# A change to a kernel

A Trainium2 kernel in Tile. Each change is traced through the code before it is run; then its result is given, and at the end why.

## The inputs

From the reference program:

~~~python
D_MODEL = 1024
BATCH = 1
SEQ = 2048
DEPTH = 1
CHUNK = 64
N_META = 16
D_MIX = D_MODEL
HEAD_DIM = 64
LRU_WIDTH = D_MIX // 4
LRU_HEADS = LRU_WIDTH // HEAD_DIM
CONV_A = 4
LRU_C = 8.0
FOX_WIDTH = D_MIX // 2
FOX_HEADS = FOX_WIDTH // HEAD_DIM
Q_BLOCK = 128
RWKV_WIDTH = D_MIX - LRU_WIDTH - FOX_WIDTH
RWKV_HEADS = RWKV_WIDTH // HEAD_DIM
W_RANK = 64
A_RANK = 64
G_RANK = 128
V_RANK = 32
GN_EPS = 64e-5
A_COLS = 2 * LRU_WIDTH
B_COLS = 3 * FOX_WIDTH + FOX_HEADS
C_COLS = 3 * RWKV_WIDTH + W_RANK + A_RANK + G_RANK
D_IN = A_COLS + B_COLS + C_COLS
C_SPLITS = (RWKV_WIDTH, 2 * RWKV_WIDTH, 3 * RWKV_WIDTH, 3 * RWKV_WIDTH + W_RANK, 3 * RWKV_WIDTH + W_RANK + A_RANK)
D_FF = 2816
CONV_F = 3
EPS = 1e-6
kernel_name = "hybrid_lru_fox_rwkv7_stream_block"
~~~

The reference program's inputs, by name, type and shape:

~~~text
x: float32 [1, 2048, 1024]
meta_tokens: float32 [16, 1024]
norm_mix_pre: float32 [1, 1024]
norm_mix_post: float32 [1, 1024]
norm_ffn_pre: float32 [1, 1024]
norm_ffn_post: float32 [1, 1024]
w_in: float32 [1, 1024, 3080]
w_out: float32 [1, 1024, 1024]
lru_conv_w: float32 [1, 4, 256]
lru_conv_b: float32 [1, 256]
lru_gate_a_w: float32 [1, 4, 64, 64]
lru_gate_a_b: float32 [1, 256]
lru_gate_x_w: float32 [1, 4, 64, 64]
lru_gate_x_b: float32 [1, 256]
lru_lambda: float32 [1, 256]
fox_f_bias: float32 [1, 8]
rwkv_mu: float32 [1, 1024]
rwkv_w0: float32 [1, 256]
rwkv_w_up: float32 [1, 64, 256]
rwkv_a0: float32 [1, 256]
rwkv_a_up: float32 [1, 64, 256]
rwkv_g_up: float32 [1, 128, 256]
rwkv_v0: float32 [0, 256]
rwkv_v_down: float32 [0, 256, 32]
rwkv_v_up: float32 [0, 32, 256]
rwkv_k_k: float32 [1, 256]
rwkv_k_a: float32 [1, 256]
rwkv_r_k: float32 [1, 4, 64]
rwkv_ln_w: float32 [1, 256]
rwkv_ln_b: float32 [1, 256]
ffn_up: float32 [1, 1024, 5632]
ffn_conv: float32 [1, 3, 5632]
ffn_down: float32 [1, 2816, 1024]
~~~

## The kernel

This version passes the check below. Parts that the changes do not touch are left out, as marked.

~~~python
from contextlib import ExitStack, nullcontext
import concourse.bass as bass
import concourse.tile as tile
from concourse import mybir
from concourse.masks import make_identity
from concourse._compat import with_exitstack
F32 = mybir.dt.float32
F32R = mybir.dt.float32r
BF16 = mybir.dt.bfloat16
I32 = mybir.dt.int32
AF = mybir.ActivationFunctionType
ALU = mybir.AluOpType
AX = mybir.AxisListType
PSUM = bass.MemoryType.PSUM
DRAM = bass.MemoryType.DRAM
P = 128
D = 1024
KD = D // P
META = 16
SEQ = 2048
T = SEQ + META
EPS = 1e-6
PAD = 64
A_ROWS = 512
C_ROWS = 1024
FF = 2816
NFF = FF // P
class Core:
    def __init__(self, tc, ctx):
# ... lines 30 to 34 left out
        self.const = ctx.enter_context(tc.tile_pool(name="const", bufs=1))
        self.ident = self.const.tile([P, P], F32, name="ident")
        make_identity(nc, self.ident[:])
        self.flip = 0
        self.root = self.apart = False
        self.turns = 0
    def n(self, s):
        self.uid += 1
        return f"{s}_{self.uid}"
    def evac(self, out, src):
        self.flip ^= 1
        if self.flip:
            self.acted = self.nc.scalar.activation(out, src, AF.Copy)
        else:
            self.nc.vector.tensor_copy(out, src)
# ... lines 50 to 55 left out
def rsqrt(nc, y, x, t):
    stt = nc.vector.scalar_tensor_tensor
    nc.vector.tensor_scalar(y.bitcast(I32), x.bitcast(I32), -0.5, RSQRT_SEED, op0=ALU.mult, op1=ALU.add)
    for _ in range(3):
# ... lines 60 to 62 left out
def rstd_from(nc, v, ss, width, apart=False):
# ... lines 64 to 68 left out
    for _ in range(3):
# ... lines 70 to 81 left out
    nc.vector.reciprocal(y, y)
    return y
def rstd_of(core, v, src, width, junk):
    ss = v[:, 4:5]
    if core.root:
        half = width // 2
        sums = ss, v[:, 5:6]
        for i, acc in enumerate(sums):
            cs = slice(half * i, half * i + half)
            core.nc.scalar.activation(junk[:, cs], src[:, cs], AF.Square, accum_out=acc)
# ... lines 92 to 107 stand in the diff
        ps = psum.tile([P, 4, P], F32, tag="mm", name=core.n("pst"))
        for k in range(4):
            nc.tensor.transpose(
                ps[:, k, :rows], xt[:rows, (k0 + k) * P : (k0 + k + 1) * P], core.ident[:rows, :rows]
            )
        ks = slice(k0, k0 + 4)
        for hi, lo, c, r0, n in pieces:
            ds_, ss_ = slice(c, c + n), slice(r0, r0 + n)
            nc.scalar.activation(hi[:, ks, ds_], ps[:, :, ss_], AF.Copy)
            nc.vector.tensor_tensor(lo[:, ks, ds_], ps[:, :, ss_], hi[:, ks, ds_], op=ALU.subtract)
def split_load(core, pool, raws, src, shape, tag):
    hi = pool.tile(shape, F32R, tag=tag + "h", name=core.n(tag + "h"))
    lo = pool.tile(shape, F32R, tag=tag + "l", name=core.n(tag + "l"))
    load_parts(core, raws, src, hi[:], lo[:])
    return hi, lo
def load_parts(core, raws, src, hi, lo):
    pool, tag, bufs = raws
    raw = pool.tile(list(hi.shape), F32, tag=tag, name=core.n("raw"), bufs=bufs)
    core.loaded = core.nc.sync.dma_start(raw[:], src)
    core.rounded = core.nc.scalar.activation(hi, raw[:], AF.Copy)
    core.nc.vector.tensor_tensor(lo, raw[:], hi, op=ALU.subtract)
def mm3(nc, out, ah, al, bh, bl, first, last, more=False):
    nc.tensor.matmul(out, ah, bh, start=first, stop=False, skip_group_check=more)
    nc.tensor.matmul(out, ah, bl, start=False, stop=False, skip_group_check=more)
    nc.tensor.matmul(out, al, bh, start=False, stop=last, skip_group_check=more)
def w_in_tokens(part):
# ... lines 134 to 140 stand in the diff
        n = sum(r for _, r in tl)
# ... lines 142 to 153 stand in the diff
def w_in_weights(core, pools, w_in, c0, scr, part):
    if part == 0:
        src = w_in[:, c0 : c0 + P].rearrange("(k p) c -> p k c", p=P)
        pair = split_load(core, pools["w"], (pools["nt"], "nt_x", None), src, [P, KD, P], "w")
    else:
        core.turns += part == 2
        pl, tags = (pools["nt"], ("nt_x", "nt_x")) if core.turns % 4 > 1 else (pools["w"], ("wh", "wl"))
        pair = [pl.tile([P, KD, P], F32R, tag=tag, name=core.n(s)) for s, tag in zip(("wh", "wl"), tags)]
    for t, kept in zip(pair, w_in_kept(scr, c0)):
        t = t[:].rearrange("p k c -> p (k c)").bitcast(F32)
        core.loaded = core.nc.sync.dma_start(*((kept, t) if part == 0 else (t, kept)))
    return pair
def w_in_step(core, pools, psum, weights, block, kind, c0, scr):
    nc = core.nc
    wh, wl = weights
    st = pools["st"]
    t0, n, tl, hi, lo = block
    ps = psum.tile([P, 512], F32, tag="mm", name=core.n("psp"))
    for k in range(KD):
        mm3(nc, ps[:, :n], wh[:, k], wl[:, k], hi[:, k], lo[:, k], k == 0, k == KD - 1)
    if kind in ("q", "k"):
        sc = 0.125 if kind == "q" else 1.0
        r0 = c0 - (512 if kind == "q" else 1024)
        oh = st.tile([P, 400], F32R, tag="sth", name=core.n("sth"))
        ol = st.tile([P, 400], F32R, tag="stl", name=core.n("stl"))
        core.acted = nc.scalar.activation(oh[:, :n], ps[:, :n], AF.Copy, scale=sc)
        nc.vector.scalar_tensor_tensor(ol[:, :n], ps[:, :n], sc, oh[:, :n], op0=ALU.mult, op1=ALU.subtract)
        nc.sync.dma_start(scr[kind + "h"][r0 : r0 + P, t0 : t0 + n], oh[:, :n].bitcast(F32))
        nc.sync.dma_start(scr[kind + "l"][r0 : r0 + P, t0 : t0 + n], ol[:, :n].bitcast(F32))
        return
    o = st.tile([P, 400], F32, tag="sth", name=core.n("stp"))
    core.evac(o[:, :n], ps[:, :n])
    if kind != "v":
        r0 = c0 if kind == "a" else c0 - 2056 + A_ROWS
        nc.sync.dma_start(scr["p"][r0 : r0 + P, PAD + t0 : PAD + t0 + n], o[:, :n])
        return
    def turn():
        r0 = c0 - 1536
        pt = psum.tile([P, 4, P], F32, tag="mm", name=core.n("psv"))
        for i, (s, rows) in enumerate(tl):
            nc.tensor.transpose(pt[:rows, i], o[:, s - t0 : s - t0 + rows], core.ident[:])
        ot = st.tile([P, 4, P], F32, tag="stv", name=core.n("stv"))
        i0 = 0
        if tl[0][1] < P:
            s, rows = tl[0]
            core.evac(ot[:rows, 0], pt[:rows, 0])
            nc.sync.dma_start(scr["v"][s : s + rows, r0 : r0 + P], ot[:rows, 0])
            i0 = 1
        m = len(tl)
        core.evac(ot[:, i0:m], pt[:, i0:m])
        s = tl[i0][0]
        nc.sync.dma_start(
            scr["v"][s : s + P * (m - i0), r0 : r0 + P].rearrange("(j p) c -> p j c", p=P), ot[:, i0:m]
        )
    return turn
def w_in_gate(core, pools, psum, w_in, blocks, scr, part):
    nc = core.nc
    c0 = 2048
    w = pools["w"].tile([P, KD, P], F32R, tag="wh", name=core.n("fw"))
    flat, kept = w[:].rearrange("p k c -> p (k c)").bitcast(F32), w_in_kept(scr, 3 * D)[0]
    if part == 0:
        raw = pools["st"].tile([P, KD, 8], F32, tag="stv", name=core.n("fraw"))
        nc.sync.dma_start(raw[:], w_in[:, c0 : c0 + 8].rearrange("(k p) c -> p k c", p=P))
        nc.vector.memset(w[:].bitcast(F32), 0.0)
        nc.scalar.activation(w[:, :, 0:8], raw[:], AF.Copy)
        nc.vector.tensor_tensor(w[:, :, 32:40], raw[:], w[:, :, 0:8], op=ALU.subtract)
        nc.sync.dma_start(kept, flat)
    else:
        nc.sync.dma_start(flat, kept)
    for t0, n, tl, hi, lo in blocks:
        ps = psum.tile([P, 512], F32, tag="mm", name=core.n("psf"))
        for k in range(KD):
            nc.tensor.matmul(ps[:, :n], w[:, k], hi[:, k], start=k == 0, stop=False)
            nc.tensor.matmul(ps[:, :n], w[:, k], lo[:, k], start=False, stop=k == KD - 1)
        a = pools["st"].tile([8, 400], F32, tag="sth", name=core.n("fa"))
        nc.scalar.activation(a[:, :n], ps[32:40, :n], AF.Copy)
# ... lines 230 to 239 stand in the diff
    def step(*args):
        after = w_in_step(core, pools, psum, *args, scr)
# ... lines 242 to 248 stand in the diff
            yield block is blocks[-1]
    last = [(w_in_weights(core, pools, w_in, c0, scr, part), kind, c0) for kind, c0 in units[-2:]]
    for block in blocks:
        for w, kind, c0 in last:
            step(w, block, kind, c0)
            yield kind == "q" and c0 == last[-1][2]
def scratch(tc, ctx, core):
    dr = ctx.enter_context(tc.tile_pool(name="scr", bufs=1, space=DRAM))
    scr = {
        "p": dr.tile([A_ROWS + C_ROWS, PAD + T], F32, name="scr_p"),
        "v": dr.tile([T, 512], F32, name="scr_v"),
        "f": dr.tile([8, T], F32, name="scr_f"),
        "ch": dr.tile([8, T], F32, name="scr_ch"),
        "cl": dr.tile([8, T], F32, name="scr_cl"),
        "den": dr.tile([8, T], F32, name="scr_den"),
        "rden": dr.tile([8, T], F32, name="scr_rden"),
        "mix": dr.tile([D, T], F32, name="scr_mix"),
        "h": dr.tile([T, D], F32, name="scr_h"),
        "ff": dr.tile([FF, SEQ], F32, name="scr_ff"),
# ... lines 268 to 273 stand in the diff
    for s in ("qh", "ql", "kh", "kl"):
        scr[s] = dr.tile([512, T], F32, name="scr_" + s)
    return scr
NH = 8
NKT = 17
NEG = -1e30
KHALF = META + 8 * P
MAX_CUTS = [0, 400, 912, 1424, 1936, 2064]
def attn_consts(core):
    nc = core.nc
    c = core.const
    core.future = c.tile([META, META], F32, name="future")
    core.futureb, core.identb = (c.tile([P, P], BF16, name=s) for s in ("futureb", "identb"))
# ... lines 287 to 291 left out
    nc.vector.tensor_copy(core.identb[:], core.ident[:])
    core.ones_row = c.tile([1, P], F32, name="ones_row")
    nc.vector.memset(core.ones_row[:], 1.0)
    core.ccol = c.tile([P, NKT, NH], F32, name="ccol")
    nc.vector.memset(core.ccol[:], 0.0)
    core.cref = c.tile([P, NKT, NH], F32, name="cref")
    core.ncref = c.tile([1, NKT, NH], F32, name="ncref")
    core.ctail = c.tile([NH, META], F32, name="ctail")
    nc.vector.memset(core.ctail[:], 0.0)
    core.ones_col = c.tile([P, 1], F32R, name="ones_col")
    nc.vector.memset(core.ones_col[:].bitcast(F32), 1.0)
    core.ones_64 = c.tile([META, 64], F32, name="ones_64")
    nc.vector.memset(core.ones_64[:], 1.0)
    core.ones_8 = c.tile([NH, 1], F32, name="ones_8")
    nc.vector.memset(core.ones_8[:], 1.0)
def gate_block(core, R, f_bias, scr, tl):
    nc = core.nc
    t0, n = tl[0][0], sum(r for _, r in tl)
    if t0 == 0:
        core.fb = core.const.tile([NH, 1], F32, name="fb")
# ... lines 312 to 321 left out
    nc.vector.tensor_tensor(x, x, a, op=ALU.subtract)
# ... lines 323 to 332 left out
    nc.scalar.activation(ch, c, AF.Copy, scale=-1.0)
    nc.vector.scalar_tensor_tensor(cl, c, -1.0, ch, op0=ALU.mult, op1=ALU.subtract)
# ... lines 335 to 337 left out
    ps = R.pe()
    for i in range(full):
        nc.tensor.transpose(ps[:, NH * i : NH * i + NH], call[:, P * i : P * i + P], core.ident[:NH, :NH])
    js = slice(j0, j0 + full)
    nc.vector.tensor_copy(core.ccol[:, js].rearrange("p j h -> p (j h)"), ps[:, : NH * full])
    if t0 + n == T:
        ps = R.pe()
        nc.tensor.transpose(ps[:META, :NH], call[:, P * full :], core.ident[:NH, :NH])
        nc.vector.tensor_copy(core.ccol[:META, NKT - 1], ps[:META, :NH])
        js = slice(j0, j0 + full + 1)
    ps = R.pe()
# ... lines 349 to 353 left out
    nc.scalar.activation(core.ncref[:, js].rearrange("p j h -> p (j h)"), ps[0:1, :w], AF.Copy, scale=-1.0)
class Attn:
    ONES = 1
    def __init__(self, core, pool, psum, more, scr):
        self.core, self.pool, self.psum, self.more, self.scr = core, pool, psum, more, scr
# ... lines 359 to 364 left out
        for i in range(self.AHEAD + 1):
# ... lines 366 to 381 left out
    def fixed(self, q, k, ones):
        if q is not None:
# ... lines 384 to 386 left out
        if k is not None:
            self.nc.gpsimd.memset(k[64:128].bitcast(F32), 0.0)
            self.nc.gpsimd.memset(k[64 : 64 + ones].bitcast(F32), 1.0)
    def next(self, s):
        self.turn[s] = (self.turn[s] + 1) % len(self.ring[s])
        return self.ring[s][self.turn[s]]
    def t(self, shape, tag, dt=F32, bufs=2):
        return self.pool.tile(shape, dt, tag=tag, name=self.core.n(tag), bufs=bufs)
    def ps(self, tag, bufs):
        return self.psum.tile([P, 512], F32, tag=tag, name=self.core.n(tag), bufs=bufs)
# ... lines 397 to 401 left out
    def keys(self, h, nt):
        nc, scr = self.nc, self.scr
        n = META + P * (nt - 1)
        r = slice(64 * h, 64 * h + 64)
# ... lines 406 to 410 left out
        else:
            (k1, v1), k2 = self.next("k"), self.next("k2")
# ... lines 413 to 427 left out
        nc, core, scr = self.nc, self.core, self.scr
        k1, k2, v1 = keys
        r = slice(64 * h, 64 * h + 64)
        t0, n, ref = META + 512 * b, 512, 4 * b
# ... lines 432 to 443 left out
        for i, (qo, rows, prior) in enumerate(qt):
# ... lines 445 to 460 left out
        ps = self.mx()
# ... lines 462 to 475 left out
    def meta(self, pool):
        nc, core, scr = self.nc, self.core, self.scr
# ... lines 478 to 485 left out
        for t, r0, src in ((k2, 0, "kh"), (q3, 0, "qh"), (k1, 0, "kh"), (k1, 64, "kl"), (q1, 0, "qh"), (q1, 64, "qh"), (q2, 0, "ql")):
# ... lines 487 to 493 left out
        ps = eight(self.mx(), META)
# ... lines 495 to 507 left out
        ps = self.mx()
# ... lines 509 to 511 left out
        ps = eight(self.mx(), META)
# ... lines 513 to 534 left out
    def pieces(b):
        ends = [META + P * (4 * b + i + 1) for i in range(4)]
        return sum(sum(a < e for a in MAX_CUTS[:-1]) for e in ends)
    def weights(self, h, b, keys, queries, fill):
        nc, core, scr = self.nc, self.core, self.scr
        k1, k2, v1 = keys
        q1, q2, bias = queries
        t0, n = META + 512 * b, 512
# ... lines 543 to 549 left out
        def group_scores(group):
            nonlocal done
            out = []
            for jj in range(0, len(group), 2):
# ... lines 554 to 557 left out
                for j, rows, c0, mw, mo in group[jj : jj + 2]:
                    w, ks = n - c0, P * j
# ... lines 560 to 573 left out
        def group_values(group, ps_, start, end):
# ... lines 575 to 578 left out
            for i, ((p, _), (j, rows, c0, mw, mo)) in enumerate(zip(ps_, group)):
                at = 64 * (i % 2)
                with core.tc.issue_after(self.scored.ins):
                    mm = nc.tensor.matmul(
# ... lines 583 to 669 left out
    AHEAD = 2
# ... lines 671 to 690 left out
        for i, step in enumerate(ready):
# ... lines 692 to 695 left out
        for _ in self.beside:
# ... lines 697 to 699 left out
def columns(core, pool, psum, vecs, name, out=None):
# ... lines 701 to 704 left out
    at = 0
    rows = pool.tile([P, P], F32, tag="colrows", name=core.n("rows"))
# ... lines 707 to 730 left out
def rwkv_consts(core, pool, psum, w):
# ... lines 732 to 762 left out
    ps = psum.tile([P, 512], F32, tag="ae", bufs=1, name=core.n("psspr"))
# ... lines 764 to 795 left out
    k["st"] = c.tile([P, 5, 2, 64], F32, name="rstate")
# ... lines 797 to 803 left out
class Rwkv:
# ... lines 805 to 810 left out
        self.core, self.pool, self.dpool, self.psum, self.epsum = core, pool, dpool, psum, epsum
        self.scr, self.k = scr, k
# ... lines 813 to 816 left out
    def ps(self):
        return self.psum.tile([P, 512], F32, tag="at", name=self.core.n("rps"), bufs=2)
    def pe(self):
        return self.epsum.tile([P, 512], F32, tag="ae", name=self.core.n("eps"), bufs=1)
    def raw(self, row, c0, c1):
        raw = self.t([P, 2, 260], "raw", bufs=2)[:, :, : c1 - c0]
        self.nc.sync.dma_start(raw, self.scr["p"][row : row + 2 * P, c0:c1].rearrange("(p r) t -> r p t", p=2))
        return raw
    def mixed(self, row, col, c0, n, outs):
        nc, k = self.nc, self.k
        raw = self.raw(C0R + row, c0 - 1, c0 + n)
# ... lines 828 to 832 left out
    def block(self, b):
# ... lines 834 to 836 left out
        c0 = PAD + self.start(b)
# ... lines 838 to 854 left out
        for rows, s, out in ((slice(0, 64), "w0_h", sig), (slice(64, 128), "a0_h", av)):
# ... lines 856 to 865 left out
        ps = self.pe()
# ... lines 867 to 884 left out
        ps = both(self.pe())
# ... lines 886 to 905 left out
        ps = self.pe()[:, : 2 * n]
# ... lines 907 to 910 left out
    def chunks(self, b, nch, sg, rav, bk, wc, bon):
        nc, k, core = self.nc, self.k, self.core
# ... lines 913 to 918 left out
        for c0 in range(0, m2, 4):
# ... lines 920 to 977 left out
        xt, xr, u1, x1 = (xu[0:64, i] for i in range(4))
# ... lines 979 to 1046 left out
        gt, rp = self.t([P, m2, CH], "gt"), rav[:, :, 0]
# ... lines 1048 to 1060 left out
        st = k["st"]
        nc.vector.tensor_copy(st[:, 0], st[:, 4])
        gain = self.ps().rearrange("p (c a t) -> p c a t", a=2, t=64)
# ... lines 1064 to 1087 left out
        on = og[:R_, 0:4].rearrange("p j t -> p (j t)")[:, : 256 * ntl].rearrange("p (q a t) -> p q a t", a=2, t=P)
        fo = og[:, 8:12].rearrange("p j t -> p (j t)")[:, : 2 * CH * nch].rearrange("p (a t) -> p a t", a=2)
        sm = self.t([P, 4, ntl * 2, 2], "gsm")
        mean, ss, r1, t0 = (sm[:R_, i] for i in range(4))
# ... lines 1092 to 1141 left out
        t0 = self.start(b) + a
# ... lines 1143 to 1186 left out
def lru_block(core, R, scr, k, b):
    nc = core.nc
    t0 = max(0, Rwkv.start(b))
    n = min(T, Rwkv.start(b + 1)) - t0
    c0 = PAD + t0
    tt = nc.vector.tensor_tensor
    stt = nc.vector.scalar_tensor_tensor
    def tl(s):
        return R.t([P, 256], s, bufs=2 if s == "lu" else 1)[:, :n]
    def raw(row, a):
# ... lines 1197 to 1206 left out
        ps = R.pe()
# ... lines 1208 to 1236 left out
class Banks:
    def __init__(self, core, pools):
        self.core, self.pools, self.wide, self.turn = core, pools, False, -1
    def next(self):
        if not self.wide:
            pool, tag, n = self.pools[-2]
        else:
            self.turn += 1
            ring = [p for p in self.pools for _ in range(p[2])]
            pool, tag, n = ring[self.turn % len(ring)]
        return pool.tile([P, 512], F32, tag=tag, name=self.core.n("pswo"), bufs=n)
def w_out_split(core, pool, w_out, scr):
    for k in range(KD):
        raw = pool.tile([P, D], F32, tag="nt_x", name=core.n("raw"))
# ... lines 1251 to 1253 left out
        hi, lo = (pool.tile([P, D], F32R, tag="nt_x", name=core.n("wo")) for _ in range(2))
# ... lines 1255 to 1261 left out
def w_out_load(core, pool, scr):
    nc = core.nc
    wh = pool.tile([P, KD, D], F32R, tag="woh", name="woh", bufs=1)
    wl = pool.tile([P, KD, D], F32R, tag="wol", name="wol", bufs=1)
# ... lines 1266 to 1269 left out
def w_out_tile(core, pool, psum, scr, w, x, meta, gain, s, rows, v, after=()):
    nc = core.nc
    wh, wl = w
# ... lines 1273 to 1276 left out
        for ins in after:
            order.enter_context(core.tc.issue_after(ins.ins))
        load_parts(core, (pool, "wr", 1), mixed, mh[:, :, :rows], ml[:, :, :rows])
    xt = pool.tile([P, D], F32, tag="wx", name=core.n("wx"))
# ... lines 1281 to 1283 left out
        ps = psum.next()
# ... lines 1285 to 1288 left out
    junk = pool.tile([P, D], BF16, tag="jk", name=core.n("jk"), bufs=1)
# ... lines 1290 to 1307 left out
        core.finished = nc.vector.tensor_tensor(x[:rows, cs], x[:rows, cs], y, op=ALU.add)
# ... lines 1309 to 1313 left out
        nc.scalar.activation(junk, y, AF.Square, accum_out=acc)
# ... lines 1315 to 1325 left out
HK = KD // 2
SUPERS = 3
# ... lines 1328 to 1332 left out
def ffn_fetch(core, pool, scr, s, rows):
    xt = pool.tile([P, D], F32, tag="nt_x", name=core.n("xt"))
    t0 = s + META - HALO
    core.nc.sync.dma_start(xt[:rows], scr["h"][t0 : t0 + rows, :])
    return xt
def ffn_norm(core, psum, xt, s, rows, rs, gain, quarters, sup, after=nullcontext):
# ... lines 1339 to 1341 left out
    for half in range(2):
        ps = psum.tile([P, 4, P], F32, tag="mm", name=core.n("pst"))
        for k in range(HK):
            k0 = P * (HK * half + k)
# ... lines 1346 to 1360 left out
def ffn_sums(core, q, after=nullcontext):
# ... lines 1362 to 1367 left out
def split(core, hi, lo, src, eng=None):
    core.nc.scalar.activation(hi, src, AF.Copy)
    (eng or core.nc.vector).tensor_tensor(lo, src, hi, op=ALU.subtract)
def ffn_operand(core, pools, q, i):
    core.slot = (getattr(core, "slot", -1) + 1) % len(pools)
# ... lines 1373 to 1407 left out
class UpWeights:
    def __init__(self, core, raws, ring, w_up, scr, j, sup):
        self.core, self.raws, self.ring, self.w_up, self.scr, self.j = core, raws, ring, w_up, scr, j
        self.own = sup == 0 and j not in EARLY
        self.raw = {s: self.load(s) for s in ("g0", "v0", "v1", "g1")} if self.own else {}
    def new(self):
        return self.raws.tile([P, HK, P], F32, tag="uq", name=self.core.n("uq"))
    def load(self, s):
        raw, j = self.new(), self.j
        if s in SUMS:
            src = self.kept(s)
        else:
            r0, c0 = 512 * int(s[1]), FF * (s[0] == "v") + P * j
            src = self.w_up[r0 : r0 + 512, c0 : c0 + P].rearrange("(k p) c -> p k c", p=P)
# ... lines 1422 to 1426 left out
    def operand(self, i):
        core, s = self.core, OPERANDS[i][0]
        if not self.own:
            raw = self.load(s)
        elif s in SUMS:
            x, y, op = SUM_OF[s]
            raw = self.raw[s] = self.raw["v0"] if s == "s3" else self.new()
            core.nc.gpsimd.tensor_tensor(raw[:], self.raw[x][:], self.raw[y][:], op=op)
            core.nc.sync.dma_start(self.kept(s), raw[:])
        else:
            raw = self.raw[s]
# ... lines 1438 to 1454 left out
def ffn_up(core, raws, ring, pool, banks, w_up, cw, scr, between, tokens):
# ... lines 1456 to 1458 left out
    units = [(sup, j) for sup in range(SUPERS) for j in range(NFF)]
    ahead = UpWeights(core, raws, ring, w_up, scr, 0, 0)
    ws, xs, own = [], [], ahead
# ... lines 1462 to 1468 left out
        core.taken = nc.scalar.activation(y[:, :n], src[:, 2 : n + 2], AF.Copy, scale=cw[:, 88 + cc : 89 + cc])
# ... lines 1470 to 1477 left out
        core.pooled = nc.gpsimd.tensor_tensor(v[:, :n], g[:, :n], v[:, :n], op=ALU.mult)
        nc.sync.dma_start(scr["ff"][P * j : P * j + P, b0 : b0 + n], v[:, :n])
    for at, (sup, j) in enumerate(units):
# ... lines 1481 to 1485 left out
        if more:
            ahead = UpWeights(core, raws, ring, w_up, scr, *units[at + 1][::-1])
        ws_next, bank = [], {}
        turn ^= 1
        for i, (name, (_, _, at_)) in enumerate(PRODUCTS.items()):
            w, x = ws[i], xs[i]
            first = at_ not in bank
# ... lines 1493 to 1527 left out
            else:
                src = ps
                if not more:
                    src = s("ga")
                    nc.scalar.activation(src, ps, AF.Copy)
                va = conv(src, 1, j, n[0])
                ending(ga, va, j, b0[0], n[0])
        ws = ws_next
DOWN_PRODUCTS = {
# ... lines 1537 to 1544 left out
def down_operands(core, raw, slot, w_down, scr, k, some=range(len(DOWN_PRODUCTS))):
    out, of = [], list(DOWN_PRODUCTS.values())
    for i in some:
        s, t = of[i][1], raw()
        if s in DOWN_SUMS:
            a = 512 * DOWN_SUMS.index(s)
            src = scr["ds"][k, :, a : a + 512]
        else:
            r0, c0 = P * (2 * k + int(s[1])), 512 * (s[0] == "r")
            src = w_down[r0 : r0 + P, c0 : c0 + 512]
        core.nc.sync.dma_start(t, src)
# ... lines 1556 to 1559 left out
class Down:
    def __init__(self, core, spool, fpool, rpool, epool, psum, scr, gain, out):
        self.core, self.spool, self.fpool, self.rpool, self.epool, self.psum = core, spool, fpool, rpool, epool, psum
        self.scr, self.gain, self.out = scr, gain, out
    def side(self, k, pair):
        core, nc = self.core, self.core.nc
        u = self.fpool.tile([P, 8, P], F32, tag="u", name=core.n("u"))
        src = self.scr["ff"][2 * P * k : 2 * P * (k + 1), 2 * P * pair : 2 * P * (pair + 1)]
        self.loaded = nc.sync.dma_start(
            u[:, 0:4].rearrange("p (j i) t -> p j (i t)", j=2), src.rearrange("(j p) t -> p j t", p=P)
        )
        if k == DOWN_PAIRS:
            fo = self.fpool.tile([P, 2, 4, P], F32R, tag="fo", name=core.n("fo"))
            split(core, fo[:, 0], fo[:, 1], u[:, 0:4])
            return {s: (fo[:, 0, i], fo[:, 1, i]) for i, s in enumerate(("b0", "a0", "b1", "a1"))}
# ... lines 1575 to 1577 left out
        tt(s2, s1, a0, op=ALU.subtract)
        tt(s3, a0, b0, op=ALU.subtract)
        tt(s4, a1, s2, op=ALU.subtract)
        fo = self.fpool.tile([P, 2, 7, P], F32R, tag="fo", name=core.n("fo"))
        split(core, fo[:, 0], fo[:, 1], u[:, 1:8])
        return {s: (fo[:, 0, i], fo[:, 1, i]) for i, s in enumerate(DOWN_SIDE)}
    def bank(self):
        return self.psum.tile([P, 512], F32, tag="dn", name=self.core.n("psd"))
    def pair(self, pair, ks, weights, ahead, rest=None, stored=False, following=None):
        core, nc = self.core, self.core.nc
        tt = nc.vector.tensor_tensor
        ps = {s: self.bank() for s in DOWN_PRODUCTS}
        if rest:
            ps["rb"] = self.bank()
        def products(k, side, some):
            for (name, (s, _)), wk in list(zip(DOWN_PRODUCTS.items(), weights(k)))[some]:
                last = k == ks[-1] and not (rest and name in ("p2", "p3", "p4"))
                mm3(nc, ps[name][:], *side[s], wk[:, 0], wk[:, 1], k == ks[0], last, stored)
        kept = []
        for i, k in enumerate(ks):
            side = self.side(k, pair)
            weights(k)
            ahead(i)
            products(k, side, slice(0, 4))
            kept.append((k, side, slice(4, None)))
            while kept and not (rest and following is None and k == ks[-2]):
                products(*kept.pop(0))
            if stored and i == DOWN_STORED:
                for name, half in zip(("p4", "rb", "p2", "p3"), self.parts):
                    if name == "rb":
                        nc.scalar.activation(ps[name][:], half[:], AF.Copy)
                    else:
                        tt(ps[name][:], ps[name][:], half[:], op=ALU.add)
            if following is not None and k == ks[-DOWN_FETCH]:
                with core.tc.issue_after(self.loaded.ins):
                    self.parts = self.fetch(following)
        if rest:
            side = self.side(DOWN_PAIRS, pair)
            for name, s, c in (("p4", "b", 0), ("rb", "b", 512), ("p2", "a", 0), ("p3", "a", 512)):
                for i in range(2):
                    wh, wl = (rest[i][:, j, c : c + 512] for j in range(2))
                    mm3(nc, ps[name][:], *side[f"{s}{i}"], wh, wl, not stored and name == "rb" and i == 0, i == 1, stored)
# ... lines 1620 to 1623 left out
        nc.scalar.activation(la, ps["p1"][:], AF.Copy)
        nc.scalar.activation(rb, ps["p5"][:], AF.Copy)
        nc.scalar.activation(lb, ps["p7"][:], AF.Copy)
# ... lines 1627 to 1635 left out
    def fetch(self, pair):
        out = []
        for i, c in ((0, 0), (0, 512), (1, 0), (1, 512)):
            t0 = P * (2 * pair + i)
            t = self.rpool.tile([P, 512], F32, tag="dq", name=self.core.n("pt"))
            self.core.nc.sync.dma_start(t[:], self.scr["part"][t0 : t0 + P, c : c + 512])
            out.append(t)
        return out
    def rows(self, pair):
        out = []
        for i in range(2):
            t0 = META + P * (2 * pair + i)
            t = self.spool.tile([P, D], F32, tag="hx", name=self.core.n("hx"))
# ... lines 1649 to 1651 left out
    def first(self, pair, ks, weights, ahead):
        nc = self.core.nc
        for i, halves in zip((1, 0), self.pair(pair, ks, weights, ahead)):
            t0 = P * (2 * pair + i)
            for c, y in enumerate(halves):
                nc.sync.dma_start(self.scr["part"][t0 : t0 + P, 512 * c : 512 * c + 512], y)
    def second(self, pair, ks, weights, ahead, rest, stored, following):
        core, nc = self.core, self.core.nc
        a, b, junk = self.pair(pair, ks, weights, ahead, rest, stored, following)
        with core.tc.issue_after(self.loaded.ins):
            hx = self.rows(pair)
        for i, halves in ((0, b), (1, a)):
            t0 = P * (2 * pair + i)
            for c, done in enumerate(add_scaled(core, self.spool, halves, self.gain, hx[i], junk)):
                if following is None:
                    nc.sync.dma_start(self.out[t0 : t0 + P, 512 * c : 512 * c + 512], done)
# ... lines 1668 to 1673 stand in the diff
HELD = 7, 8
class Beside:
    def __init__(self, pace):
        self.pace, self.due, self.gens = pace, 0.0, []
    def add(self, gen):
        self.gens.append(gen)
    def step(self):
        while self.gens:
            try:
                next(self.gens[0])
                return True
            except StopIteration:
                self.gens.pop(0)
        return False
    def advance(self):
        self.due += self.pace if self.gens else 0.0
        while self.due >= 1.0:
            self.due -= 1.0
            if not self.step():
                break
    def finish(self):
        while self.step():
            pass
def recurrences(core, R, lk, f_bias, scr, blocks, part):
    for blk in blocks:
        gate_block(core, R, f_bias, scr, blk[2])
        yield
    for b in ((0, 1, 2), (3, 4, 5), (6, 7, 8))[part]:
        gen = R.block(b)
        while next(gen) != R.SOLVED:
            yield
        yield from R.ending
        R.ending = gen
        yield from lru_block(core, R, scr, lk, b)
_INS = [
    "x", "meta_tokens", "norm_mix_pre", "norm_mix_post", "norm_ffn_pre", "norm_ffn_post", "w_in", "w_out",
# ... lines 1710 to 1713 left out
_OUTS = [((1, SEQ, D), "float32")]
@with_exitstack
def hybrid_block_kernel(ctx: ExitStack, tc: tile.TileContext, args, out):
    a = {s: v[0] if s != "meta_tokens" else v for s, v in args.items()}
    nc = tc.nc
    core = Core(tc, ctx)
    scr = scratch(tc, ctx, core)
    x, meta = a["x"], a["meta_tokens"]
    out = out[0]
    base = core.const
    def run(gen):
        for _ in gen:
            pass
    def pool(es, name, bufs, **kw):
        return es.enter_context(tc.tile_pool(name=name, bufs=bufs, **kw))
    right = {"side": "right"}
    early = {"reuse_waits": "tile"}
    def spread(pl, vec, name):
        t = pl.tile([P, D], F32, tag=name, name=name)
        nc.sync.dma_start(t[:], vec.rearrange("(o n) -> o n", o=1).broadcast_to([P, D]))
# ... lines 1734 to 1736 left out
    with ExitStack() as p1:
        core.const = pool(p1, "const1", 1)
        dp = pool(p1, "dp", 2, space=DRAM)
        rec = ExitStack()
        ps_rw = pool(rec, "ps_rw", 2, space=PSUM, **right)
        ps_ae = pool(rec, "ps_ae", 1, space=PSUM, **right)
        gp = pool(rec, "gp", 1, **right)
        rp = pool(rec, "rp", 1, **right)
        with ExitStack() as p1a:
            ps_mm = pool(p1a, "ps_mm", 5, space=PSUM)
            g_pre = spread(pool(p1a, "gpre", 1), a["norm_mix_pre"], "g_pre")
# ... lines 1748 to 1765 stand in the diff
                        core, gp, ps_ae,
                        {
                            s[5:]: (v.rearrange("h d -> (h d)") if s == "rwkv_r_k" else v)
                            for s, v in a.items() if s.startswith("rwkv_")
                        },
                    )
                    lk = lru_consts(
                        core, gp, ps_ae,
                        {
# ... lines 1775 to 1779 left out
                    columns(core, gp, ps_ae, [a["ffn_conv"].rearrange("i (r p) -> (i r) p", p=P)], "", cw)
                    R = Rwkv(core, rp, dp, ps_rw, ps_ae, scr, rk)
                    beside = Beside(PACE)
                i = READY + 1 if part == 0 else 1
                for whole in units:
                    if whole and i == READY + 1:
                        beside.add(recurrences(core, R, lk, a["fox_f_bias"], scr, blocks, part))
                    beside.advance()
                    if not whole:
# ... lines 1789 to 1801 stand in the diff
        rec.close()
        p2 = ExitStack()
        ps_wo = [pool(p2, "ps_wo", 2, space=PSUM, **right)]
        with ExitStack() as p1b:
            more = pool(p1b, "ps_more", 1, space=PSUM, **right, **early)
            at = Attn(core, pool(p1b, "ap", 2, **early), pool(p1b, "ps_at", 1, space=PSUM), more, scr)
            pool(p1b, "pad", 1, **right).tile([P, 23872], F32, name="pad")
            at.run(pool(p1b, "mt", 1, **right, **early), pool(p1b, "k2", 1, **right, **early))
    qp = pool(ctx, "qp", 1, **early)
    gf = pool(ctx, "gf", 1, **early)
    with ExitStack() as p3:
# ... lines 1813 to 1819 left out
        tiles = [
            [(i, f, r) for i, (f, r) in enumerate(FFN_TILES) if f < FBLK * 2 * s + FBLK + FN and f + r > FBLK * 2 * s]
            for s in range(SUPERS)
        ]
        rs = {}
        with p2:
# ... lines 1826 to 1833 left out
            for i, (f, rows) in enumerate(FFN_TILES):
                with tc.issue_after(at.steps[-2].ins) if i in HELD else nullcontext():
                    rs[i] = w_out_tile(
                        core, wp, banks, scr, w, x, meta, g_post, f + META - HALO, rows,
# ... lines 1838 to 1842 left out
                if i == LATE:
                    with tc.issue_after(core.finished.ins):
                        at.later.pop()[2]()
                for _ in range(NORMS if i > LATE else 0):
                    if todo:
                        q, f, rows = todo.pop(0)
                        xt = ffn_fetch(core, np_, scr, f, rows)
                        ffn_norm(core, ps_n, xt, f, rows, rs[q], g_fpre, quarters[0], 0)
# ... lines 1851 to 1865 left out
        def between(sup, j):
            for _ in range(1 + (j % 4 == 3) if sup else 0):
                next(later, None)
# ... lines 1869 to 1877 left out
            elif sup == SUPERS:
                if j in DOWN_FROM:
                    raw = lambda: tmp.tile([P, 512], F32, tag="uq", name=core.n("raw"))[:]
                    k = DOWN_FROM.index(j)
                    some = range(min(len(DOWN_PRODUCTS), len(down) - len(DOWN_PRODUCTS) * k))
                    ws[k] = down_operands(core, raw, slot, a["ffn_down"], scr, k, some)
            elif fetched:
                q, f, rows, xt = fetched.pop(0)
                fetch()
                behind = lambda: tc.issue_after(core.conved.ins)
                if rs[q] is None:
                    junk = ps_n.tile([P, 512], F32, tag="mm", name=core.n("psj"))
                    v = rsv[:rows, 6 * q : 6 * q + 6]
                    sums_ = v[:, 4:5], v[:, 5:6]
                    for half, acc in enumerate(sums_):
                        with tc.issue_after(core.taken.ins):
                            nc.scalar.activation(
                                junk[:rows], xt[:rows, 512 * half : 512 * half + 512], AF.Square, accum_out=acc
                            )
                    with behind():
                        rs[q] = rstd_root(core, v, sums_, D)
                ffn_norm(core, ps_n, xt, f, rows, rs[q], g_fpre, quarters[sup], sup, behind)
                if not fetched:
                    sums.append(ffn_sums(core, quarters[sup], lambda: tc.issue_after(core.pooled.ins)))
            else:
                for _ in range(2):
                    next(sums[-1], None)
        later = down_sums(core, tmp, a["ffn_down"], scr, lambda: tc.issue_after(core.pooled.ins))
# ... lines 1906 to 1909 left out
    with ExitStack() as p4:
# ... lines 1911 to 1914 left out
        g_fpost = dpe.tile([P, D], F32, tag="gain", name="g_fpost")
        dpo = pool(p4, "dpo", 2, **early)
        dws = [pool(p4, f"dw{i}", n, **early) for i, n in enumerate(DOWN_SLOTS[:2])]
        dpe = [dpe] * 2 + [pool(p4, "dpe1", 1, **early)] * 3
        dwn = pool(p4, "dwn", 1, **early)
        dws += [pool(p4, f"dw{i + 2}", n, **early) for i, n in enumerate(DOWN_SLOTS[2:])]
        down[:0] = [dws[i] for i, n in DOWN_TURNS for _ in range(n)]
        steps = Down(core, dpo, dpf, dwr, dpe, ps_d, scr, g_fpost, out)
        pairs = SEQ // (2 * P)
        ended = core.taken.ins, core.conved.ins
        def weights(k):
            have = ws.setdefault(k, [])
            if len(have) < len(DOWN_PRODUCTS):
                raw = lambda: dwr.tile([P, 512], F32, tag="dq", name=core.n("raw"))[:]
                with ExitStack() as behind:
                    for ins in ended if k in range(*DOWN_HELD) else ():
                        behind.enter_context(tc.issue_after(ins))
                    some = range(len(have), len(DOWN_PRODUCTS))
                    have += down_operands(core, raw, slot, a["ffn_down"], scr, k, some)
            return have
        rest = []
        for i in range(2):
            rest.append(dwn.tile([P, 2, D], F32R, tag=f"r{i}", name=core.n("dwn")))
        for pair in range(pairs - 1):
            def ahead(i):
                if pair == DOWN_REST and i == DOWN_AHEAD:
                    for i, t in enumerate(rest):
                        at = P * (2 * DOWN_PAIRS + i)
                        with tc.issue_after(steps.loaded.ins):
                            load_parts(core, (dpo, "hx", None), a["ffn_down"][at : at + P, :], t[:, 0], t[:, 1])
            steps.first(pair, range(DOWN_CUT), weights, ahead)
            if pair == 1:
                gain = a["norm_ffn_post"].rearrange("(o n) -> o n", o=1).broadcast_to([P, D])
                nc.sync.dma_start(g_fpost[:], gain)
        def ahead(i):
# ... lines 1950 to 1954 left out
        for pair in range(pairs - 1):
            following = pair + 1 if pair < pairs - 2 else None
            steps.second(pair, range(DOWN_CUT, DOWN_PAIRS), weights, lambda i: None, rest, True, following)
def kernel(**inputs):
# ... lines 1959 to 1965 left out
    for name in _INS:
        a = _np.ascontiguousarray(inputs[name])
        arrays[f"in_{name}_dram"] = a
        args[name] = nc.dram_tensor(
# ... lines 1970 to 1977 left out
~~~

## The check

Each version is built for the chip and then run in the instruction-level simulator with its race detector on. The run must end, and the outputs must be finite and agree with the reference within bounds. A version can fail by a data race, a semaphore race, a deadlock, NaN or inf, wrong values, a read of memory that it has not written, or a refusal by the build. The simulator fills memory that was never written with NaN and refuses most reads of bytes that still belong to an earlier tile. Tile gives a tile its slot at its first write; tiles of one tag take their slots in the order in which the code first writes them, while other ready work may be reordered; a deadlock over slots is found when the kernel is built.

## Change 1, to the kernel above

~~~diff
--- before.py
+++ after.py
@@ -92,16 +92,17 @@
         return rstd_root(core, v, sums, width)
     core.nc.scalar.activation(junk, src, AF.Square, accum_out=ss)
     return rstd_from(core.nc, v, ss, width, core.apart)
-def norm_transpose(core, pools, psum, src, rows, gain, pieces, after=nullcontext):
+def normed(core, pools, src, rows, gain):
     nc = core.nc
     xt = pools["nt"].tile([P, D], F32, tag="nt_x", name=core.n("xt"))
     nc.sync.dma_start(xt[:rows], src)
     junk = pools["st"].tile([P, D], BF16, tag="stv", name=core.n("xj"))
     v = pools["nt"].tile([P, 6], F32, tag="rs", name=core.n("rs"))
-    with after():
-        rs = rstd_of(core, v[:rows], xt[:rows], D, junk[:rows])
+    rs = rstd_of(core, v[:rows], xt[:rows], D, junk[:rows])
     nc.vector.scalar_tensor_tensor(xt[:rows], xt[:rows], rs, gain[:rows], op0=ALU.mult, op1=ALU.mult)
-    transpose_split(core, psum, xt, rows, pieces)
+    return xt
+def norm_transpose(core, pools, psum, src, rows, gain, pieces):
+    transpose_split(core, psum, normed(core, pools, src, rows, gain), rows, pieces)
 def transpose_split(core, psum, xt, rows, pieces):
     nc = core.nc
     for k0 in range(0, KD, 4):
@@ -134,7 +135,7 @@
     tiles = [(0, META)] + [(META + P * i, P) for i in range(SEQ // P)]
     cuts = ((0, 4, 7), (7, 10, 13), (13, 15, 17))[part]
     return [tiles[a:e] for a, e in zip(cuts, cuts[1:])]
-def w_in_norm(core, pools, psum, x, meta, gain, part):
+def w_in_blocks(core, pools, part):
     blocks = []
     for b, tl in enumerate(w_in_tokens(part)):
         t0 = tl[0][0]
@@ -142,12 +143,38 @@
         hi = pools["xn"].tile([P, KD, n], F32R, tag=f"xh{b}", name=core.n("xh"))
         lo = pools["xn"].tile([P, KD, n], F32R, tag=f"xl{b}", name=core.n("xl"))
         blocks.append((t0, n, tl, hi, lo))
+    return blocks
+def w_in_norm(core, pools, psum, x, meta, gain):
+    blocks = w_in_blocks(core, pools, 0)
     for t0, n, tl, hi, lo in blocks:
         for s, rows in tl:
             src = meta if s < META else x[s - META : s - META + rows, :]
-            late = part == 1 and (s, rows) not in blocks[0][2][:2]
-            after = (lambda: core.tc.issue_after(core.rounded.ins)) if late else nullcontext
-            norm_transpose(core, pools, psum, src, rows, gain, [(hi, lo, s - t0, 0, rows)], after)
+            norm_transpose(core, pools, psum, src, rows, gain, [(hi, lo, s - t0, 0, rows)])
+    return blocks
+def w_in_ahead(core, pools, psum, x, gain, scr, part):
+    nc = core.nc
+    for b, tl in enumerate(w_in_tokens(part)):
+        for s, rows in tl:
+            xt = normed(core, pools, x[s - META : s - META + rows, :], rows, gain)
+            for k0 in range(0, KD, 4):
+                ps = psum.tile([P, 4, P], F32, tag="mm", name=core.n("pst"))
+                for k in range(4):
+                    nc.tensor.transpose(ps[:, k], xt[:, (k0 + k) * P : (k0 + k + 1) * P], core.ident[:])
+                o = pools["st"].tile([P, 4, P], F32, tag="stv", name=core.n("xs"))
+                core.evac(o[:], ps[:])
+                c = s - tl[0][0]
+                nc.sync.dma_start(scr["xt"][part - 1, b, :, k0 : k0 + 4, c : c + P], o[:])
+            yield
+def w_in_fetch(core, pools, scr, part):
+    nc = core.nc
+    blocks = w_in_blocks(core, pools, part)
+    for b, (t0, n, tl, hi, lo) in enumerate(blocks):
+        for k0 in range(0, KD, 2):
+            ks = slice(k0, k0 + 2)
+            raw = lo[:, ks].bitcast(F32)
+            nc.sync.dma_start(raw, scr["xt"][part - 1, b, :, ks, :n])
+            nc.scalar.activation(hi[:, ks], raw, AF.Copy)
+            nc.vector.tensor_tensor(lo[:, ks], raw, hi[:, ks], op=ALU.subtract)
     return blocks
 def w_in_kept(scr, c0):
     return scr["wk"][c0 // P]
@@ -230,10 +257,9 @@
         o = pools["st"].tile([8, 400], F32, tag="stl", name=core.n("fo"))
         nc.vector.tensor_tensor(o[:, :n], ps[0:8, :n], a[:, :n], op=ALU.add)
         nc.sync.dma_start(scr["f"][:, t0 : t0 + n], o[:, :n])
-    yield False
-    yield True
+        yield
 def w_in_part(core, pools, psum, w_in, blocks, scr, part):
-    yield from w_in_gate(core, pools, psum, w_in, blocks, scr, part)
+    gate = w_in_gate(core, pools, psum, w_in, blocks, scr, part)
     units = [("c", 2056 + P * i) for i in range(8)] + [("a", P * i) for i in range(4)]
     units += [(s, c + P * i) for s, c in (("k", 1024), ("v", 1536), ("q", 512)) for i in range(4)]
     waiting = [None]
@@ -242,7 +268,17 @@
         if waiting[0]:
             waiting[0]()
         waiting[0] = after
-    for kind, c0 in units[:-2]:
+    first = 2 if part else 0
+    some = [(w_in_weights(core, pools, w_in, c0, scr, part), kind, c0) for kind, c0 in units[:first]]
+    for block in blocks:
+        next(gate)
+        yield part == 0 and block is blocks[-1]
+        for w, kind, c0 in some:
+            step(w, block, kind, c0)
+            yield block is blocks[-1]
+    if part:
+        yield True
+    for kind, c0 in units[first:-2]:
         w = w_in_weights(core, pools, w_in, c0, scr, part)
         for block in blocks:
             step(w, block, kind, c0)
@@ -268,6 +304,7 @@
         "part": dr.tile([SEQ, D], F32, name="scr_part"),
         "us": dr.tile([NFF, P, 4 * 512], F32, name="scr_us"),
         "wo": dr.tile([KD, 2, P, D], F32, name="scr_wo"),
+        "xt": dr.tile([2, 2, P, KD, 384], F32, name="scr_xt"),
         "wk": dr.tile([3 * D // P + 1, 2, P, D], F32, name="scr_wk"),
         "ds": dr.tile([DOWN_PAIRS, P, 4 * 512], F32, name="scr_ds"),
     }
@@ -1668,6 +1705,7 @@
             if following is not None:
                 nc.sync.dma_start(self.out[t0 : t0 + P, :], hx[i][:])
 READY = 13
+AHEAD = range(1, 13, 2), range(4, 18, 4)
 PACE = 1.25
 WIDE = (0, 5)
 LATE, NORMS = 8, 2
@@ -1748,18 +1786,20 @@
             pools = {"xn": pool(p1a, "xn", 1), "nt": pool(p1a, "nt", 4), "w": pool(p1a, "w", 2), "st": pool(p1a, "st", 2)}
             sums = up_sums(core, pool(p1a, "us", 1), a["ffn_up"], scr, EARLY)
             split_out = w_out_split(core, pools["nt"], a["w_out"], scr)
-            following = w_in_norm(core, pools, ps_mm, x, meta, g_pre, 0)
+            ahead = [w_in_ahead(core, pools, ps_mm, x, g_pre, scr, part) for part in (1, 2)]
             for part in range(3):
-                blocks = following
+                blocks = w_in_fetch(core, pools, scr, part) if part else w_in_norm(core, pools, ps_mm, x, meta, g_pre)
                 if part == 0:
                     zeros = pools["st"].tile([P, PAD], F32, tag="sth", name="zeros")
                     nc.vector.memset(zeros[:], 0.0)
                     for r in range(0, A_ROWS + C_ROWS, P):
                         nc.gpsimd.dma_start(scr["p"][r : r + P, 0:PAD], zeros[:])
                 units = w_in_part(core, pools, ps_mm, a["w_in"], blocks, scr, part)
-                for _ in range(READY if part == 0 else 0):
+                for i in range(READY if part == 0 else 0):
                     while not next(units):
                         pass
+                    if i in AHEAD[0]:
+                        next(ahead[0])
                 if part == 0:
                     attn_consts(core)
                     rk = rwkv_consts(
@@ -1789,13 +1829,13 @@
                         continue
                     if part == 1 and i > 1:
                         next(split_out, None)
+                    if part == 1 and i in AHEAD[1]:
+                        next(ahead[1])
                     if part and i % 2 == 0:
                         with tc.issue_after(core.loaded.ins):
                             next(sums, None)
                     i += 1
                 run(sums) if part == 2 else None
-                if part < 2:
-                    following = w_in_norm(core, pools, ps_mm, x, meta, g_pre, part + 1)
         beside.finish()
         for _ in R.ending:
             pass
~~~

### Trace

1. The hunks, in order.
 - `norm_transpose` is split into `normed` (tags `nt_x`, `stv`, `rs`) and a wrapper; the `after` argument goes.
 - `w_in_norm` now serves part 0 only. Its tile creation moves to `w_in_blocks` (tags `xh0/xl0/xh1/xl1`).
 - `w_in_ahead` (new) writes transposed tokens to `scr["xt"]` through `mm` and `stv`. `w_in_fetch` (new) reads them back into `lo`, then forms `hi` and `lo`.
 - `w_in_gate` now yields once per block.
 - `w_in_part` interleaves the gate with the first two units when `part` is 1 or 2 (tags `wh`, `wl`, `mm`).
 - `scratch` gains `xt`, shape `[2, 2, P, KD, 384]`.
 - `AHEAD` is a new module name.
 - The main loop drives `ahead[0]` in part 0 and `ahead[1]` in part 1, and fetches at the start of parts 1 and 2.

2. Does `normed` return the data that `transpose_split` needs? It loads `xt[:rows]`, forms `rs`, scales in place and returns `xt`. The wrapper passes the same `rows` and `pieces`. The only caller left, `w_in_norm`, passes no `after`. Closed by `return xt`.

3. Are all tiles of parts 1 and 2 stored before they are fetched?
 - The cuts give part 1 tiles 7..9 and 10..12, six in all, and part 2 tiles 13..14 and 15..16, four in all.
 - `range(1, 13, 2)` is 1, 3, 5, 7, 9, 11: six calls, all inside the thirteen READY trips 0..12. Each `next` performs one whole tile and stops at its `yield`, so the sixth call has stored the sixth tile.
 - `range(4, 18, 4)` is 4, 8, 12, 16: four calls.
 - In part 1 the whole-yields are two from `some` on the last block, one from `if part: yield True`, twenty from `units[2:-2]` and two at the end, which is 25. Since `i` starts at 1, it reaches 16.
 Every tile is traced before its fetch.

4. Do the `xt` indices match?
 - In part 1, block 0, the offsets `c` are 0, 128, 256, filling 384 columns, and `n` is 384. In part 2 they are 0 and 128, and `:n` reads 256. No unwritten column is read.
 - The store takes `o`, `[P, 4, P]`, into a `[P, 4, P]` slice. The fetch takes `[P, 2, n]` into `lo[:, ks]`.
 - The reads go by the same DRAM tile, so Tile holds each fetch behind the stores of its bytes.
 Closed by `scr["xt"][part - 1, b, :, ks, :n]`, which has the writer's index order.

5. Is the in-place split legal? `raw` is a float32 view of `lo`. ScalarE reads it to write `hi`, then VectorE reads `raw` and `hi` and writes `lo` over the same elements in the same shape. The operands are all in SBUF with equal access patterns, so each element is read at the address it is written to. The matmuls then read `lo` as written by VectorE. Closed by `tensor_tensor(lo[:, ks], raw, hi[:, ks], ...)`.

6. Part 0 of `w_in_part`: `first` is 0, so `some` is empty.
 - The first `next(gate)` allocates the gate's `wh`, and block 0's products are traced. The second trip traces block 1. The yield values are False, then True, as before.
 - No unit weight is created until both gate blocks are traced, so the gate's `wh` can be released by work that precedes it all.
 Part 0 holds.

7. Part 1 of `w_in_part`: how many `wh` tiles are live at once?
 - `gate = w_in_gate(...)` only makes a generator; no line of its body runs yet.
 - `some = [(w_in_weights(...)) ... for kind, c0 in units[:first]]` runs first, with `first` = 2. In part 1, `core.turns += part == 2` adds 0, and part 0 never reaches that line. So `core.turns % 4 > 1` is False and both units take `pools["w"]` with tags `("wh", "wl")`.
 - The pool is `pool(p1a, "w", 2)`, and no `bufs` override appears on these tiles. Unit 0 (c0 = 2056) takes one `wh` slot and unit 1 (c0 = 2184) the other, each first written by the DMA from `kept`.
 - `next(gate)` then runs `w = pools["w"].tile([P, KD, P], F32R, tag="wh", ...)` and `nc.sync.dma_start(flat, kept)`. This is the third `wh` tile, first written third. It needs unit 0's or unit 1's slot back.

8. When can that slot come back? A tile is released after all its accessors. Unit 0's `wh` is read by `step(w, block, kind, c0)` for block 0 and again for block 1; unit 1's likewise. Both readings are traced after the first `next(gate)`. So the gate's weight DMA waits on unit matmuls that stand later in the code.

9. Could the scheduler run those unit matmuls ahead of the gate and free the slot?
 - Ready work may be reordered, so lateness in the code alone does not settle it.
 - The gate's block 0 product needs `ps = psum.tile([P, 512], F32, tag="mm", name=core.n("psf"))`, first written by `nc.tensor.matmul(ps[:, :n], w[:, k], hi[:, k], start=k == 0, ...)`, which reads the gate's `w`.
 - Unit 0's block 0 product needs `ps = psum.tile([P, 512], F32, tag="mm", name=core.n("psp"))` from the same `ps_mm` pool and tag, first written later in the code.
 - Tiles of one tag are first written in code order, so unit 0's `psp` may not be first written before the gate's `psf`, even with free banks among the five.
 The way out by reordering is shut.

10. The cycle, in one line: gate `w` waits for unit 0's or unit 1's `wh` slot; that slot waits for the unit's block 1 matmuls; those write `mm` tiles that come after the gate's `psf`; `psf` is first written by a matmul that reads gate `w`. No member can go first. The old code traced the gate entirely before any unit's weights, so only the finished units of the previous part held slots.

11. Part 2, briefly: the first unit makes `core.turns` 1 (pool `w`), the second makes it 2 (pool `nt`, tag `nt_x` twice). Only one `wh` is held, so the gate takes the other slot. The cycle belongs to part 1.

12. The remaining places: `AHEAD` at module level is apart from the indented `AHEAD = 2`, which is read as `self.AHEAD`. The `stv` tile of `w_in_ahead` is `[P, 4, P]` F32, the size already used by the `v` turn. Its transposes use full 128-row tiles into 512 fp32, one 2 KiB bank by the Trainium skill's PSUM page. Nothing here comes before the cycle.

13. Forecast: the token round trip through `xt` is covered and correctly indexed. The interleaved gate in part 1 asks for a third `wh` tile out of two slots while both holders wait behind the gate in the `mm` order. That does not depend on timing, and it is met when slots are assigned, before any simulated run. A deadlock over slots at build time is expected.

Verdict before the run: it deadlocks (chance of passing: 5 in 100).

### Result

The version deadlocked.

~~~text
DeadlockException: Deadlock detected!
Tile fw_448_3314 (needed by I-3315, InstDMACopy from kernel.py::249) is waiting for a slot of tag 'wh' of pool 'w' (bufs=2); all of that tag's slots are held by wh_444_3306, wh_446_3310.
Tile wl_512_3810 (needed by I-3812, InstDMACopy from kernel.py::191) is waiting for a slot of tag 'wl' of pool 'w' (bufs=2); all of that tag's slots are held by wl_445_3307, wl_447_3311.
Tile rwxf_888_6528 (needed by I-6529, InstMemset from kernel.py::1025) is waiting for a slot of tag 'rw_xf' of pool 'rp' (bufs=1); all of that tag's slots are held by rwxf_738_5393.
If the tiles on a line above must be live at the same time, raise bufs= for their tag or give some of them another tag.
  line 2014, in kernel: with _tile.TileContext(nc, schedule_with_timeline_sim=True) as tc:
~~~

## Trying a fix

Steps 7 to 10 found it: `fw_448_3314` is part 1's gate tile, and `wh_444_3306` and `wh_446_3310` are the two `some` units' weights in pool `w`, `bufs=2`. The `wl` line is the next unit's, stuck behind them; the `rw_xf` line likely follows. The gate needs another slot.

~~~diff
--- before.py
+++ after.py
@@ -237,5 +237,6 @@
     nc = core.nc
     c0 = 2048
-    w = pools["w"].tile([P, KD, P], F32R, tag="wh", name=core.n("fw"))
+    pl, tag = (pools["nt"], "nt_x") if part == 1 else (pools["w"], "wh")
+    w = pl.tile([P, KD, P], F32R, tag=tag, name=core.n("fw"))
     flat, kept = w[:].rearrange("p k c -> p (k c)").bitcast(F32), w_in_kept(scr, 3 * D)[0]
     if part == 0:
~~~

In part 1 the gate takes one of four `nt_x` slots, of the same size, so no space is added. Earlier holders finish without it, and both its blocks are traced before `split_out` or `ahead[1]` asks for that tag. Part 2 keeps one unit and the gate in `wh`. The interleaving and the early loads stay. The risk is that the `rw_xf` line is a separate fault in left-out lines, or that the `xt` round trip hides one. Chance of passing: 86 in 100.

The patched version passed the check.

The pass confirms that moving part 1's gate tile to `nt_x` cures the build fault. The patched version then ran in the simulator only, not on a chip. It also shows that the `rw_xf` line, a guess at left-out lines, was no separate fault. The interleaving stays. Given up is one of four `nt_x` slots while the gate runs. Part 2 needs no mending.

## Why change 1 failed

The deciding rule is that tiles of one tag are first written in code order, here for the `mm` tiles of gate and units. It comes from the check's text, the two buffers from the code. Before the change, the gate ran through all blocks before any unit of its part loaded weights, so a slot it waited for was held only by work that could finish without it.

On a chip. The build stops while the instructions are being ordered, so no program exists and nothing reaches a chip.

The trace in hindsight. The forecast was right, and steps 7 to 10 decided it. The message names the tag, the pool, the buffer count and the holders that they predict.

The counts of step 3 hold on a recount: six tiles and six calls for part 1, four and four for part 2, 25 whole-yields in part 1.

The patched version leaves part 2 as step 11 counted it, and it passes, which bears that step out. It also keeps the `scr["xt"]` round trip and the in-place split of steps 3 to 5, so those pass the check as well. The trace did not foresee the message's `wl` and `rw_xf` lines. Both went away with the one repair, so they were consequences of the first.

To carry over. When a change first writes several tiles of a tag before a step that takes another tile of that tag, count the tiles live at that step against `bufs`. Then check whether the holders' remaining accessors must come behind the waiting step, through data or, as here, through the order of first writes to tiles of another tag.
